# A change to a kernel

A Trainium2 kernel in raw Bass. Each change is traced through the code before it is run; then its result is given, and at the end why.

## The inputs

From the reference program:

~~~python
D_MODEL = 1024
BATCH = 1
SEQ = 1024
DEPTH = 1
SSM_GROUP = 16
SSM_GROUPS = 32
SSM_WIDTH = SSM_GROUP * SSM_GROUPS
SSM_STATE = 64
HEAD_DIM = 64
HEADS_PER_GROUP = 8
ATTN_PATTERNS = ((128, 1), (512, 4), (2048, 16))
N_ATTN_GROUPS = 3
ATTN_WIDTH = HEADS_PER_GROUP * HEAD_DIM
QKV_WIDTH = N_ATTN_GROUPS * ATTN_WIDTH
QBLK = 128
IN_WIDTH = SSM_WIDTH + 3 * QKV_WIDTH + 2 * D_MODEL
SPLIT_POINTS = (SSM_WIDTH, SSM_WIDTH + QKV_WIDTH, SSM_WIDTH + 2 * QKV_WIDTH,
                SSM_WIDTH + 3 * QKV_WIDTH, SSM_WIDTH + 3 * QKV_WIDTH + D_MODEL)
N_EXPERTS = 64
TOP_K = 8
N_EXPERT_GROUPS = 8
TOPK_GROUPS = 4
EXPERT_HIDDEN = 256
SHARED_HIDDEN = 256
ROUTED_SCALE = 2.5
DISPATCH_BLK = 128
LN_EPS = 1e-5
DEEPNORM_ALPHA = (2 * DEPTH) ** 0.25
DEEPNORM_BETA = (8 * DEPTH) ** -0.25
kernel_name = "s5_dilated_attn_gated_moe_deepnorm"
~~~

The reference program's inputs, by name, type and shape:

~~~text
x: float32 [1, 1024, 1024]
w_in: float32 [1, 1024, 7168]
b_in: float32 [1, 7168]
ssm_lam_re: float32 [1, 32, 64]
ssm_lam_im: float32 [1, 32, 64]
ssm_log_dt: float32 [1, 32]
ssm_b_re: float32 [1, 32, 64, 16]
ssm_b_im: float32 [1, 32, 64, 16]
ssm_c_re: float32 [1, 32, 16, 64]
ssm_c_im: float32 [1, 32, 16, 64]
ssm_d: float32 [1, 32, 16]
w_glu: float32 [1, 512, 512]
w_br_ssm: float32 [1, 512, 1024]
w_br_attn: float32 [1, 512, 1024]
w_out: float32 [1, 1024, 1024]
ln1_g: float32 [1, 1024]
ln1_b: float32 [1, 1024]
router_w: float32 [1, 1024, 64]
router_bias: float32 [1, 64]
exp_w_gate: float32 [1, 64, 1024, 256]
exp_w_up: float32 [1, 64, 1024, 256]
exp_w_down: float32 [1, 64, 256, 1024]
sh_w_gate: float32 [1, 1024, 256]
sh_w_up: float32 [1, 1024, 256]
sh_w_down: float32 [1, 256, 1024]
ln2_g: float32 [1, 1024]
ln2_b: float32 [1, 1024]
~~~

## The kernel

This version passes the check below. Parts that the changes do not touch are left out, as marked.

~~~python
from contextlib import ExitStack
import numpy as np
import concourse.bass as bass
from concourse import mybir
F32 = mybir.dt.float32
F32R = mybir.dt.float32r
BF16 = mybir.dt.bfloat16
FP16 = mybir.dt.float16
I32 = mybir.dt.int32
ALU = mybir.AluOpType
ACT = mybir.ActivationFunctionType
AX = mybir.AxisListType
P = 128
D = 1024
L = 1024
KD = D // P
NT = L // P
# ... lines 18 to 22 left out
NG, NH, DH = 3, 8, 64
HP = NH // 2
# ... lines 25 to 43 left out
        self.eng, self.sem, self.base, self.n = eng, sem, 0, 0
# ... lines 45 to 53 left out
        self.before, self.n, self.per_turn = self.base + self.n, 0, per_turn
# ... lines 55 to 61 left out
def mm3(eng, out, lh, ll, rh, rl, first, last):
    eng.matmul(out, lh, rh, start=first, stop=False, skip_group_check=True)
    eng.matmul(out, lh, rl, start=False, stop=False, skip_group_check=True)
    return eng.matmul(out, ll, rh, start=False, stop=last, skip_group_check=True)
# ... lines 66 to 77 left out
    def sem(self, name):
        self.sems.append(self.nc.alloc_semaphore(name))
        return self.sems[-1]
def constants(nc, m):
# ... lines 82 to 94 left out
    def write_masks(pool):
# ... lines 96 to 103 left out
        ch.do(pool.tensor_tensor(odd, odd, near, ALU.subtract))
# ... lines 105 to 157 left out
    for part in (6.28125, 1.9350051879882812e-3, 3.0199159819e-7):
# ... lines 159 to 173 left out
def s5_powers(pool, ch, t, pr, pi):
    pool.wait_ge(t["bar_ready"], 1)
    half = 1
    while half < T:
# ... lines 178 to 183 left out
        ch(pool.tensor_tensor(pr[:, :, new], wide[0], wide[1], ALU.subtract))
# ... lines 185 to 187 left out
class FirstWeights:
    RAW, WR, TURNS = 3, 2, NG * HP
    def __init__(self, m, io):
        self.raw = m.sb("w_raw_first", [P, 2048])
        self.hi, self.lo = m.sb("w_hi_first", [P, 1024], F32R), m.sb("w_lo_first", [P, 1024], F32R)
        self.v_raw = m.sb("v_w_raw", [P, self.RAW, 512])
        by_k = lambda t: t.rearrange("p (k n) -> p k n", k=KD)
        self.qk_raw, self.both = by_k(self.raw[:, 0:1024]), self.raw[:, 1024:2048].rearrange("p (a b) -> p a b", a=4)
        self.k_first = self.both.rearrange("p a (b c) -> p (a b) c", b=2)
        self.q_hi, self.q_lo = by_k(self.hi[:, :]), by_k(self.lo[:, :])
# ... lines 198 to 212 left out
    def split_hi(self, act):
        act.wait_ge(self.ld_qk, 16)
        act.activation(self.q_hi, self.qk_raw, ACT.Copy, scale=-LO).then_inc(self.hi_made, 1)
    def split_lo(self, dve):
        dve.wait_ge(self.hi_made, 1)
        dve.scalar_tensor_tensor(out=self.q_lo, in0=self.qk_raw, scalar=-LO, in1=self.q_hi.bitcast(F32),
                                 op0=ALU.mult, op1=ALU.subtract).then_inc(self.lo_made, 1)
def mixer_input(nc, m, cst, io, xT_hi, xT_lo, keep, scr, first):
    with ExitStack() as stack:
# ... lines 222 to 278 left out
        def split_hi(act, k):
# ... lines 280 to 282 left out
            act.activation(w_hi[:, k % WR, :], w_raw[:, k % RAW, :], ACT.Copy).then_inc(w_hi_made, 1)
# ... lines 284 to 287 left out
        def s5_inputs(dve, ch):
# ... lines 289 to 292 left out
            for o, x, y, op in ((par["fac_re"], less, lbi, ALU.add), (par["fac_im"], lbi, less, ALU.subtract)):
# ... lines 294 to 300 left out
            for part, op in enumerate((ALU.subtract, ALU.add)):
# ... lines 302 to 311 left out
        def s5_outputs(dve, ch, step):
# ... lines 313 to 321 left out
            elif part == 0:
                ch.do(dve.tensor_tensor(c_pow[:, 0], pp[0], pp[1], ALU.subtract))
            else:
                ch.do(dve.scalar_tensor_tensor(out=c_pow[:, 1], in0=pp[0], scalar=-1.0, in1=pp[1],
                                               op0=ALU.mult, op1=ALU.subtract))
# ... lines 327 to 393 left out
        def opening_tensor(pe, fill):
            for k in range(KD):
                hi_lo = ((xT_hi, w_hi, x_hi_made, w_hi_made), (xT_hi, w_lo, None, w_lo_made), (xT_lo, w_hi, x_lo_made, None))
# ... lines 397 to 408 left out
                for s in range(NT):
                    ins = mm3(pe, u_bank(s), xT_hi[:, k, s:L:NT], xT_lo[:, k, s:L:NT],
# ... lines 411 to 455 left out
        def opening_scalar(act):
# ... lines 457 to 459 left out
            def high(k):
                act.wait_ge(ld_x[k], 16)
                act.activation(xT_hi[:, k, :], x_cols[:, k, :], ACT.Copy).then_inc(x_hi_made, 1)
            def reversed_powers():
                act.wait_ge(pow_ready, 1)
                for n, name in enumerate(("re", "im")):
                    src = par["pow_" + name]
                    act.activation(par["rpow_" + name][:, :, :], src[:, :, T - 1::-1], ACT.Copy).then_inc(rpow_ready, 1)
                    for j in range(2):
                        sign = -1.0 if n and j else 1.0
                        act.activation(par["scan_fac"][:, n, PAIRS * j:PAIRS * j + PAIRS], src[:, :, T], ACT.Copy, scale=sign).then_inc(rpow_ready, 1)
# ... lines 471 to 483 left out
            def keep_states(it):
                act.wait_ge(v_done, it + 1)
                act.activation(keep["states"][:, :, 2 * it:2 * it + 2, 1:NCH + 1],
                               ps_v.rearrange("p a r k -> p r a k"), ACT.Copy).then_inc(v_copied, 1)
            def responses(it):
                act.wait_ge(turned, it + 1)
                act.activation(ut_of(it), ps_ut[it % 2], ACT.Copy).then_inc(copied_u, 1)
                if it:
                    keep_states(it - 1)
                act.activation(wt_stage[:, :, :, :], ps_wt[it % 2], ACT.Copy).then_inc(copied_w, 1)
                act.wait_ge(k_done, it + 1)
                act.activation(k_resp[:, 4 * it:4 * it + 4, :].rearrange("p (j r) c -> p r j c", r=2), ps_k[0:SSM_C], ACT.Copy).then_inc(k_copied, 1)
# ... lines 496 to 499 left out
        def opening_vector(dve):
            ch = Chain(dve, dve_ch)
            def split_lo(k):
                dve.wait_ge(w_hi_made, k + 1)
                dve.tensor_tensor(w_lo[:, k % WR, :], w_raw[:, k % RAW, :], w_hi[:, k % WR, :].bitcast(F32),
                                  ALU.subtract).then_inc(w_lo_made, 1)
# ... lines 506 to 508 left out
            def low(k):
                dve.wait_ge(x_hi_made, k + 1)
                dve.tensor_tensor(xT_lo[:, k, :], x_cols[:, k, :], xT_hi[:, k, :].bitcast(F32), ALU.subtract).then_inc(x_lo_made, 1)
# ... lines 512 to 536 left out
            def stage(it):
# ... lines 538 to 545 left out
                ch(dve.tensor_tensor(w_stage[:, it % 2, :, 0, :], w_prod[:, 0, :, :], w_prod[:, 1, :, :], ALU.subtract))
# ... lines 547 to 559 left out
class LateBuffers:
    def __init__(self, nc):
        with ExitStack() as stack:
            t = Memory(nc, stack)
            both = lambda name, k, n=P: [t.sb(f"{name}_{part}", [P, k, n], F32R) for part in ("hi", "lo")]
# ... lines 565 to 577 left out
            self.hi, self.lo = ([t_[part] for t_ in (gs, ga, bs, ba)] for part in range(2))
# ... lines 579 to 591 left out
def attention(nc, m, cst, io, xT_hi, xT_lo, keep, scr, first, late, merged, opening):
    with ExitStack() as stack:
# ... lines 594 to 596 left out
        NBLK, NU, TURNS = 8, 16, NG * HP
        GU = NU * HP
# ... lines 599 to 610 left out
        both = first.both
# ... lines 612 to 615 left out
        ps_all = a.ps("ps_mixer", [P, 8, 512])
# ... lines 617 to 634 left out
        y_raw, y_tok, y_T = keep["ut_all"], keep["u_tok"], merged[:, 0:4, :]
        HALVES = 2 * HP
        s5_op = first.v_raw[:, :, :].rearrange("p a b -> p (a b)").rearrange("p (j n) -> p j n", j=2)
        PAIR_AT = (7, 15, 19, 23, 27, 31, 33, 36, 38, 41, 44, 46, 49, 51, 53, 55)
        LATE = 16 * (HP - 1)
# ... lines 640 to 655 left out
        def block_cols(g, blk, before=False):
# ... lines 657 to 671 left out
        def width(w):
            h, blk, h2 = unit(w)
            return 256 if has_before(h // HP, blk) else P
# ... lines 675 to 683 left out
        def act_split_v(act, n):
# ... lines 685 to 690 left out
            act.activation(w_hi[:, n % WR, :], w_raw[:, n % RAW, :], ACT.Copy).then_inc(vw_hi_made, 1)
        def dve_split_v(dve, n):
            dve.wait_ge(vw_hi_made, n + 1)
            dve.tensor_tensor(w_lo[:, n % WR, :], w_raw[:, n % RAW, :], w_hi[:, n % WR, :].bitcast(F32),
                              ALU.subtract).then_inc(vw_lo_made, 1)
# ... lines 696 to 702 left out
        def pe_v_step(pe, g, half, k, banks):
            n = 2 * KD * g + KD * half + k
            pe.wait_ge(vw_lo_made, n + 1)
            for bank in banks:
                blk = 4 * half + bank
                if k == 0 and half:
                    pe.wait_ge(v_evac, NBLK * g + bank + 1)
                if k == 0 and not half and g:
                    if bank < 2:
                        pe.wait_ge(m_ready, GU * g - 1 + bank)
                    else:
                        pe.wait_ge((tc_even, tc_odd)[bank - 2], GU * g // 2)
                lhs = [tokens(x[:, k, :], g, blk) for x in (xT_hi, xT_lo)]
                ins = mm3(pe, ps_st[:, bank, :], lhs[0], lhs[1], w_hi[:, n % WR, :], w_lo[:, n % WR, :], k == 0, k == KD - 1)
# ... lines 717 to 741 left out
        def sp_turn(sp, h):
            for half in range(2):
# ... lines 744 to 748 left out
                sp_store(sp, h // HP, h % HP, half)
        def raw_of(n):
            return k_first if n == 1 else qk_raw
        def act_split(act, n):
# ... lines 753 to 759 left out
            act.activation(qk_hi[which], raw_of(n), ACT.Copy, scale=1.0 if which else -LO).then_inc(qk_hi_made, 1)
        def dve_split(dve, n):
            which = n % 2
            dve.wait_ge(qk_hi_made, n + 1)
            hi = qk_hi[which].bitcast(F32)
            if which:
                ins = dve.tensor_tensor(qk_lo[which], raw_of(n), hi, ALU.subtract)
            else:
                ins = dve.scalar_tensor_tensor(out=qk_lo[which], in0=raw_of(n), scalar=-LO, in1=hi, op0=ALU.mult, op1=ALU.subtract)
            ins.then_inc(qk_lo_made, 1)
        def pe_project(pe, step, h):
# ... lines 771 to 777 left out
            for k in (2 * part, 2 * part + 1):
                ins = mm3(pe, ps_p[:, half, :], qk_hi[which][:, k, :], qk_lo[which][:, k, :],
                          xT_hi[:, k, 512 * half:512 * half + 512], xT_lo[:, k, 512 * half:512 * half + 512],
# ... lines 781 to 786 left out
        def act_high(act, h, which, half):
            n, g, two = 4 * h + 2 * which + half, h // HP, (q_two, k_two)[which][h % 2]
# ... lines 789 to 799 left out
        def dve_low(dve, h, which, half):
            n, g, par = 4 * h + 2 * which + half, h // HP, h % 2
            for h2 in range(2):
# ... lines 803 to 806 left out
                dve.scalar_tensor_tensor(out=half_out(out, g, half), in0=half_in(ps_p[rows, half, :], g), scalar=bias_of(which, h, rows),
                                         in1=half_out(two[rows, :], g, half).bitcast(F32), op0=ALU.add, op1=ALU.subtract).then_inc(proj_lo, 1)
# ... lines 809 to 813 left out
        def pe_score(pe, w):
            h, blk, h2 = unit(w)
            g, par, before = h // HP, h % 2, has_before(h // HP, blk)
# ... lines 817 to 836 left out
        def pe_values(pe, w):
            h, blk, h2 = unit(w)
            g, hp = divmod(h, HP)
# ... lines 840 to 880 left out
        def dve_max(dve, w):
            h, blk, h2 = unit(w)
            g, n = h // HP, width(w)
            if w % NU % 8 == 0 and 0 < h <= 2 * HP:
                dve.wait_ge(stored[w % NU // 8], 16 * h)
            elif w % NU % 8 == 0 and h:
                dve.wait_ge(o_used, 2 * (h - 2 * HP - 1) + w % NU // 8 + 1)
# ... lines 888 to 904 left out
        def dve_units(dve, g, chw):
            for w in range(GU * g, GU * (g + 1) + 2):
# ... lines 907 to 934 left out
                if own and h % HP == HP - 1 and h + 1 < TURNS and u in (5, 8):
# ... lines 936 to 943 left out
        def act_turned(act, w):
# ... lines 945 to 948 left out
            act.activation(probs_T[:, 0, 0:n], ps_st[:, 2, 0:n], ACT.Copy).then_inc(tc_even, 1)
        def act_units(act, g):
            for w in range(GU * g, GU * (g + 1) + 1):
# ... lines 952 to 974 left out
                if own and h % HP == HP - 1 and h + 1 < TURNS and u in (4, 7):
                    act_split_v(act, 2 * KD * (g + 1) + u // 7)
        def half_of(n):
            hp, half = divmod(n, 2)
            return hp, half, NU * (2 * HP + hp) + 8 * (half + 1)
        def sp_load_prev(sp, n):
# ... lines 981 to 985 left out
            for g in range(NG - 1):
                for j in range(2):
                    sp.wait_ge(stored[j], 16 * (HP * g + hp + 1))
# ... lines 989 to 1027 left out
                                start=False, stop=(g2 == 1), skip_group_check=True)
            ins.then_inc(s5_done, 1)
        def dve_s5(dve, p):
            w = GU * (NG - 1) + PAIR_AT[p] - 2
            dve.wait_ge(s5_done, p + 1)
            dve.wait_ge(o_ready, w + 1)
            dve.tensor_copy(y_raw[:, 2 * P * p:2 * P * p + 2 * P], ps_o[:, w % 2, 2 * P:4 * P]).then_inc(s5_evac, 1)
        by_head = lambda t: t.rearrange("p b (h c) -> p b h c", c=ROW)
        by_group = lambda t: t.rearrange("p b g (h c) -> p b g h c", c=ROW)
        def weights(n):
            w = late.wts[:, n % 2, :]
            three = lambda at: w[:, at:at + 24].rearrange("p (b g h) -> p b g h", b=4, g=3)
            return three(0), three(24), three(48), three(72), w[:, 96:104].rearrange("p (b h) -> p b h", b=4), w[:, 104:112].rearrange("p (b h) -> p b h", b=4)
        def dve_shift(dve, ch, n):
            hp, half, units = half_of(n)
            shift, _, _, _, low, _ = weights(n)
            dve.wait_ge(ld_prev[n % 2], 32 * (n // 2 + 1))
            dve.wait_ge(m_ready, units)
            before, own = by_group(late.prev[:, n % 2])[:, :, :, :, DH + 1], by_head(o_stage[:, 4 * half:4 * half + 4, :])[:, :, :, DH + 1]
            ch.do(dve.tensor_tensor(low, before[:, :, 0], before[:, :, 1], ALU.min))
            ch.do(dve.tensor_tensor(low, low, own, ALU.min))
            ch(dve.tensor_tensor(shift[:, :, 0:2], before, low.unsqueeze(2).broadcast_to((P, 4, 2, 2)), ALU.subtract))
            dve.tensor_tensor(shift[:, :, 2], own, low, ALU.subtract).then_inc(shift_ready, 1)
        def act_shift(act, n):
            shift, raised, _, _, _, _ = weights(n)
            act.wait_ge(shift_ready, n + 1)
            if n:
                act.wait_ge(wts_ready, n)
            act.activation(raised.rearrange("p b g h -> p (b g h)"), shift.rearrange("p b g h -> p (b g h)"), ACT.Exp, scale=-1.0).then_inc(exp_ready, 1)
        def dve_weights(dve, ch, n):
            hp, half, units = half_of(n)
            _, raised, shares, wts, total, inverse = weights(n)
            before, own = by_group(late.prev[:, n % 2])[:, :, :, :, DH], by_head(o_stage[:, 4 * half:4 * half + 4, :])[:, :, :, DH]
            dve.wait_ge(exp_ready, n + 1)
            dve.wait_ge(p_ready, units)
            ch(dve.tensor_tensor(shares[:, :, 0:2], raised[:, :, 0:2], before, ALU.mult))
            ch.do(dve.tensor_tensor(shares[:, :, 2], raised[:, :, 2], own, ALU.mult))
            ch.do(dve.tensor_tensor(total, shares[:, :, 0], shares[:, :, 1], ALU.add))
            ch.do(dve.tensor_tensor(total, total, shares[:, :, 2], ALU.add))
            ch.do(dve.reciprocal(inverse, total))
            if n >= 2:
                dve.wait_ge(y_ready, n - 1)
            dve.tensor_tensor(wts, raised, inverse.unsqueeze(2).broadcast_to((P, 4, 3, 2)), ALU.mult).then_inc(wts_ready, 1)
        def pool_merge(pool, ch, n):
            hp, half, units = half_of(n)
            wts = weights(n)[3]
            prev, own = late.prev[:, n % 2], by_head(o_stage[:, 4 * half:4 * half + 4, :])[:, :, :, 0:DH]
            pool.wait_ge(wts_ready, n + 1)
            pool.wait_ge(o_evac, units)
            flat = prev.rearrange("p b g (h c) -> p b (g h) c", c=ROW)[:, :, :, 0:DH]
            ch.do(pool.tensor_tensor(own, own, wts[:, :, 2].unsqueeze(3).broadcast_to((P, 4, 2, DH)), ALU.mult))
            ch.do(pool.tensor_tensor(flat, flat, wts[:, :, 0:2].rearrange("p b g h -> p b (g h)").unsqueeze(3).broadcast_to((P, 4, 4, DH)), ALU.mult))
            ch.do(pool.tensor_tensor(flat[:, :, 0:2], flat[:, :, 0:2], own, ALU.add))
            pool.sem_inc(o_used, 1)
            ch.do(pool.tensor_tensor(flat[:, :, 0:2], flat[:, :, 0:2], flat[:, :, 2:4], ALU.add))
            pool.sem_inc(y_ready, 1)
        LAST_ORDER = (0, 1, 2, 3)
        NAMES = ("gs", "ga", "bs", "ba")
        KS, BANK = (KD, KD, 4, 4), (6, 4, 2, 0)
        raw, hi, lo, sig, bias = late.raw, late.hi, late.lo, late.sig, late.bias
        (y_hi, y_lo), (ya_hi, ya_lo) = late.y2, late.ya
        rhs = ((xT_hi, xT_lo), (xT_hi, xT_lo), late.y2, late.ya)
        ld_m, hi_made, lo_made, done = ([a.sem(f"m_{n}_{what}") for n in NAMES] for what in ("ld", "hi", "lo", "done"))
# ... lines 1091 to 1096 stand in the diff
        tile = lambda t, s: t[:, :, P * s:P * s + P]
        by_slot = lambda row, h: row.rearrange("p (t s) -> p s t", s=NT)[:, 4 * h:4 * h + 4, :]
        bank = lambda b: ps_all[:, b, :]
        four = lambda b: ps_all[:, b, :].rearrange("p (c t) -> p c t", c=4)
        part = lambda t, n: t[:, n % 4, 512 * (n // 4):512 * (n // 4) + 512]
        half = lambda h: slice(512 * h, 512 * h + 512)
        tokens_of_head = lambda t, hp, f: t[:, hp, half(f)]
        w_in = io["w_in"][0].rearrange("(q k) n -> q k n", k=KD)
        src = (lambda j: w_in[:, :, bass.ds(C_GS + P * j, P)], lambda j: w_in[:, :, bass.ds(C_GA + P * j, P)],
               lambda j: io["w_br_ssm"][0].rearrange("(c p) n -> p c n", p=P)[:, :, bass.ds(P * j, P)],
               lambda j: io["w_br_attn"][0].rearrange("(c p) n -> p c n", p=P)[:, :, bass.ds(P * j, P)])
        def sp_last_group(sp):
            for n in range(2):
                sp_load_prev(sp, n)
            for p in range(2):
                sp_load_op(sp, p)
            for w in range(GU):
                if w in (1, 9, 17, 25):
                    sp_load_qk(sp, 2 * TURNS - 4 + w // 8)
                if w == LATE - 15:
                    sp.wait_ge(qk_lo_made, 2 * TURNS)
                    load(sp, 0, 0)
                if w in PAIR_AT and PAIR_AT.index(w) + 2 < PAIRS:
                    sp_load_op(sp, PAIR_AT.index(w) + 2)
                if w == LATE:
                    sp.wait_ge(proj_done, 4 * TURNS)
                    sp.wait_ge(s_ready, NU * (TURNS - 1))
                    sp_load_glu(sp)
                if w == PAIR_AT[-1]:
                    sp.wait_ge(s5_done, PAIRS)
                    for n in (1, 2, 3):
                        load(sp, n, 0)
                if w % 8 == 6 and w >= 14:
                    n = w // 8 - 1
                    sp_store_y(sp, n)
                    if n + 2 < HALVES:
                        sp_load_prev(sp, n + 2)
            for i in range(2):
                sp_load_y(sp, i)
            sp_store_y(sp, HALVES - 1)
        def sp_load_glu(sp):
            w_d = io["w_glu"][0].rearrange("(c p) n -> p c n", p=P)
            for k in range(4):
                sp.dma_start(late.glu_raw[k], w_d[:, k, :]).then_inc(ld_glu, 16)
        def act_glu(act, k):
            if k == 0:
                act.wait_ge(ld_glu, 64)
            act.activation(late.glu_hi[:, k, :], late.glu_raw[k], ACT.Copy).then_inc(glu_hi_made, 1)
        def dve_glu(dve, k):
            dve.wait_ge(glu_hi_made, k + 1)
            dve.tensor_tensor(late.glu_lo[:, k, :], late.glu_raw[k], late.glu_hi[:, k, :].bitcast(F32), ALU.subtract).then_inc(glu_lo_made, 1)
        def load(sp, w, j):
            sp.dma_start(raw[w], src[w](j)).then_inc(ld_m[w], 16)
        def sp_load_y(sp, i):
            hp = LAST_ORDER[i]
            for j in range(2):
                sp.wait_ge(y_stored[j], 32 * (hp + 1))
            if i >= 2:
                sp.wait_ge(ya_turned, 2 * (i - 1))
            sp.dma_start(late.y_att[i % 2], scr["y"].rearrange("(p s) c -> p s c", s=NT)[:, :, P * hp:P * hp + P]).then_inc(ld_y[i % 2], 16)
        def sp_tail(sp):
            for w in (0, 1):
                sp.wait_ge(lo_made[w], 1)
                load(sp, w, 1)
            for i in (2, 3):
                sp_load_y(sp, i)
            for w in (2, 3):
                sp.wait_ge(lo_made[w], 1)
                load(sp, w, 1)
            for j in range(KD - 2):
                for w in range(4):
                    sp.wait_ge(lo_made[w], j + 2)
                    load(sp, w, j + 2)
        def turns(eng, turn):
            with eng.Fori(1, KD - 1) as j:
                turn(eng, j, True)
            turn(eng, KD - 1, False)
        def pe_product(pe, w, h):
            for k in range(KS[w]):
                ins = mm3(pe, bank(BANK[w] + h), hi[w][:, k, :], lo[w][:, k, :], rhs[w][0][:, k, half(h)], rhs[w][1][:, k, half(h)],
                          k == 0, k == KS[w] - 1)
            ins.then_inc(done[w], 1)
        def pe_turn(pe, j, more):
            for w in range(4):
                pe.wait_ge(lo_made[w], j + 1)
                pe.wait_ge(sig_made[w] if w < 2 else (prod_made, out_made)[w - 2], 2 * j)
                for h in range(2):
# ... lines 1184 to 1192 stand in the diff
        def pe_first_gate(pe, k):
            if k == 0:
                pe.wait_ge(lo_made[0], 1)
            for h in range(2):
                ins = mm3(pe, bank(BANK[0] + h), hi[0][:, k, :], lo[0][:, k, :], xT_hi[:, k, half(h)], xT_lo[:, k, half(h)], k == 0, k == KD - 1)
                if k == KD - 1:
                    ins.then_inc(done[0], 1)
        def pe_turn_slot(pe, s):
# ... lines 1201 to 1222 stand in the diff
                if n >= 2:
                    pe.wait_ge(z_sig, n - 1)
                c, cols = n % 4, half(n // 4)
                for k in range(4):
                    ins = mm3(pe, bank(2 + n % 2), late.glu_hi[:, k, P * c:P * c + P], late.glu_lo[:, k, P * c:P * c + P],
                              y_hi[:, k, cols], y_lo[:, k, cols], k == 0, k == 3)
                ins.then_inc(z_done, 1)
# ... lines 1230 to 1241 stand in the diff
                pe_product(pe, 3, h)
            turns(pe, pe_turn)
        def split_hi(act, w, n):
            act.wait_ge(ld_m[w], 16 * n)
            act.activation(hi[w][:, :, :], raw[w], ACT.Copy).then_inc(hi_made[w], 1)
        def split_lo(dve, w, n):
            dve.wait_ge(hi_made[w], n)
            dve.tensor_tensor(lo[w][:, :, :], raw[w], hi[w][:, :, :].bitcast(F32), ALU.subtract).then_inc(lo_made[w], 1)
        def act_gate(act, w, j, h):
            act.wait_ge(done[w], 2 * j + h + 1)
            act.activation(sig[:, w, half(h)], bank(BANK[w] + h), ACT.Sigmoid, bias=bias[:, w:w + 1]).then_inc(sig_made[w], 1)
        def act_turn(act, j, more):
            act.wait_ge(gate_bias_ready, j + 1)
            for w in range(4):
                if w < 2:
                    for h in range(2):
                        act.wait_ge(prod_made if w == 0 else added, 2 * j if w == 0 else j)
                        act_gate(act, w, j, h)
                if more:
                    act.wait_ge(done[w], 2 * j + 2)
                    split_hi(act, w, j + 2)
        def act_heads(act, i):
            hp = LAST_ORDER[i]
# ... lines 1265 to 1270 stand in the diff
            act.wait_ge(o_ready, GU * NG)
            for s in range(NT):
                act.activation(y_tok[:, s, :].rearrange("p (g c) -> p g c", c=SSM_C),
# ... lines 1274 to 1282 stand in the diff
                    act.activation(part(z_out, n), bank(2 + n % 2), ACT.Sigmoid).then_inc(z_sig, 1)
# ... lines 1284 to 1297 stand in the diff
                for h in range(2):
                    act_gate(act, w, 0, h)
            for w in (1, 2, 3):
                act.wait_ge(done[w], 2)
                split_hi(act, w, 2)
            turns(act, act_turn)
        def dve_heads(dve, i):
            hp = LAST_ORDER[i]
            for f in range(2):
                dve.wait_ge(ya_hi_made, 2 * i + f + 1)
                dve.tensor_tensor(tokens_of_head(ya_lo, hp, f), bank(f), tokens_of_head(ya_hi, hp, f).bitcast(F32), ALU.subtract).then_inc(ya_lo_made, 1)
        def dve_products(dve, j, more):
            whole = merged[:, bass.ds(j, 1), :].rearrange("p o t -> p (o t)")
            slots = lambda h: bank(h).rearrange("p (s t) -> p s t", s=4)
            dve.wait_ge(sig_made[0], 2 * j + 2)
            for h in range(2):
                dve.wait_ge(done[2], 2 * j + h + 1)
                out = merged[:, bass.ds(j, 1), :].rearrange("p o (t s) -> p (o s) t", s=NT)[:, 4 * h:4 * h + 4, :]
                dve.tensor_tensor(out, slots(BANK[2] + h), by_slot(sig[:, 0, :], h), ALU.mult).then_inc(prod_made, 1)
            if more:
                split_lo(dve, 2, j + 2)
            dve.wait_ge(sig_made[1], 2 * j + 2)
            for h in range(2):
                dve.wait_ge(done[3], 2 * j + h + 1)
                dve.tensor_tensor(by_slot(sig[:, 1, :], h), slots(BANK[3] + h), by_slot(sig[:, 1, :], h), ALU.mult).then_inc(out_made, 1)
            dve.wait_ge(out_made, 2 * j + 2)
            dve.wait_ge(prod_made, 2 * j + 2)
            dve.tensor_tensor(whole, whole, sig[:, 1, :], ALU.add).then_inc(added, 1)
            if more:
                split_lo(dve, 3, j + 2)
        def dve_turn(dve, j, more):
            for w in range(2):
                if more:
                    split_lo(dve, w, j + 2)
            dve_products(dve, j, more)
        def dve_tail(dve, chw):
            dve_weights(dve, chw, HALVES - 1)
            dve.wait_ge(gelu_made, NT)
# ... lines 1336 to 1356 stand in the diff
            turns(dve, dve_turn)
        with nc.Block() as block:
            @block.sync
            def _(sp):
                opening_sync(sp)
                sp_load_bias(sp, 0)
                sp_load_qk(sp, 2)
                for g in range(NG):
                    for n in range(2 * KD * g + RAW, 2 * KD * (g + 1)):
                        sp_load_v(sp, n)
                        if n == RAW:
                            sp_load_qk(sp, 3)
                    if g + 1 < NG:
                        sp_load_bias(sp, g + 1)
                        for n in range(2 * KD * (g + 1), 2 * KD * (g + 1) + RAW):
                            sp_load_v(sp, n)
                    if g < NG - 1:
                        for h in range(HP * g, HP * (g + 1)):
                            sp_turn(sp, h)
                            if h == 1:
                                sp_expand_k(sp)
                sp_last_group(sp)
                sp_tail(sp)
            @block.tensor
            def _(pe):
                def first_quarter(pe):
                    pe.wait_ge(first.u_evac, 3)
                    for step in range(4):
                        pe_project(pe, step, 0)
                opening_tensor(pe, first_quarter)
                pe.wait_ge(first.states_kept, SSM_G // 4)
                for step in range(4, 16):
                    pe_project(pe, step, 0)
                for g in range(NG):
                    pe_values_weights(pe, g)
                    if g == 0:
                        for step in range(EARLY):
                            pe_project(pe, step, 1)
                    pe_units(pe, g)
                pe_tail(pe)
            @block.scalar
            def _(act):
                opening_scalar(act)
                act_split(act, 1)
                for half in range(2):
                    act_high(act, 0, 0, half)
                act_split(act, 2)
                act_high(act, 0, 1, 0)
                for n in range(WR):
                    act_split_v(act, n)
                act_high(act, 0, 1, 1)
                for g in range(NG):
                    for n in range(2 * KD * g + WR, 2 * KD * (g + 1)):
                        act_split_v(act, n)
                    act_units(act, g)
                act_tail(act)
            @block.vector
            def _(dve):
                opening_vector(dve)
                chw = Chain(dve, wts_sem)
                dve.wait_ge(cst["ready"], 1)
                dve.wait_ge(first.ld_bias_T, 16)
                b_q = keep["bias_T"][:, C_Q // P:C_Q // P + TURNS]
# ... lines 1420 to 1445 left out
            def _(pool):
# ... lines 1447 to 1456 left out
                with pool.Fori(2, NCH + 1) as k:
                    ch.loop(k - 2, 4)
                    now = lambda lo, hi: st[:, lo:hi, bass.ds(k, 1)]
                    before = st[:, :, bass.ds(k - 1, 1)].rearrange("p a o -> p (a o)").unsqueeze(1).broadcast_to((P, 2, 2 * PAIRS))
                    col = lambda j, lo, hi: scan_prod[:, j, lo:hi].unsqueeze(2)
# ... lines 1462 to 1480 left out
class ItemRows:
    def __init__(self, m, merged, scr):
# ... lines 1483 to 1487 left out
        with ExitStack() as first:
            early = Memory(m.nc, first)
            self.act = [early.sb("act_" + n, [P, KD, L], F32R) for n in ("hi", "lo")]
# ... lines 1491 to 1543 left out
    def select(self, dve, chi, n, width):
        e = dve.value_load(self.item_e[0:1, bass.ds(n, 1)], min_val=0, max_val=NE - 1)
        chi.do(dve.tensor_tensor(self.place[:, :], self.pos_m[:, :, bass.ds(e, 1)].rearrange("p s o -> p (s o)"),
                                 self.item_base[:, bass.ds(n, 1)].broadcast_to((P, NT)), ALU.subtract))
# ... lines 1548 to 1572 left out
def project_and_route(nc, m, cst, io, merged, it, scr):
    with ExitStack() as stack:
# ... lines 1575 to 1591 left out
        hi, lo = [part_w(w_hi, i) for i in range(2)], [part_w(w_lo, i) for i in range(2)]
# ... lines 1593 to 1633 left out
        names = ("m_hi", "m_lo", "wo_hi", "wo_lo", "done", "read", "eps", "summed", "centred", "squared", "root", "ready",
# ... lines 1635 to 1638 left out
        (mh, ml, wh, wl, done, read, eps_ready, summed, centred, squared, root, ready,
# ... lines 1640 to 1714 left out
        def routing_pool(pool):
# ... lines 1716 to 1743 left out
            for n in range(3):
                ch.do(pool.tensor_copy(piece(n), rest[n]))
                if n < 2:
                    ch.do(pool.tensor_tensor(rest[n + 1], rest[n], piece(n), ALU.subtract))
# ... lines 1748 to 1754 left out
        def routing_tensor(pe):
            def product(s, j):
                pair = s if s < 4 else s % 2
                for hf in range(2):
                    ins = mm3(pe, ps[:, pair, hf, :], act_hi[:, j, P * s:P * s + P], act_lo[:, j, P * s:P * s + P],
                              w_hi[:, j, 512 * hf:512 * hf + 512], w_lo[:, j, 512 * hf:512 * hf + 512], j == 0, j == KD - 1)
                if j == KD - 1:
                    ins.then_inc(done, 1)
# ... lines 1763 to 1773 left out
            def logits(half):
# ... lines 1775 to 1779 left out
                for k in range(KD):
                    ins = mm3(pe, ps_l[0:NE, half, :], r_hi[:, k, :], r_lo[:, k, :], act_hi[:, k, cols], act_lo[:, k, cols],
                              k == 0, k == KD - 1)
                ins.then_inc(logits_done, 1)
            def gate_up(n, which=(0, 1)):
# ... lines 1785 to 1789 left out
                for w in which:
                    pe.wait_ge(sh_lo_made, w + 1)
                    for k in range(KD):
                        ins = mm3(pe, ps_s[:, 2 * (n % 2) + w, :], hi[w][:, k, P * c:P * c + P], lo[w][:, k, P * c:P * c + P],
# ... lines 1794 to 1796 left out
            def down(s):
# ... lines 1798 to 1800 left out
                for half in range(2):
                    for c in range(2):
                        ins = mm3(pe, ps_s[:, 2 * (s % 2) + half, :], h_hi[:, c, tile], h_lo[:, c, tile],
# ... lines 1804 to 1859 left out
        def routing_scalar(act):
            for j in range(KD):
                act.activation(tiles_of(act_hi[:, j, :]), tokens_of(merged[:, j, :]), ACT.Copy).then_inc(mh, 1)
                act.wait_ge(ld_w[j % 2], 16 * (j // 2 + 1))
                act.activation(w_hi[:, j, :], w_raw[:, j % 2, :], ACT.Copy).then_inc(wh, 1)
            act.wait_ge(ld_r, 16)
            act.activation(r_hi[:, :, :], r_raw[:, :, :], ACT.Copy).then_inc(r_hi_made, 1)
            act.wait_ge(eps_ready, 1)
            def statistics(s):
# ... lines 1869 to 1871 left out
                act.activation(junk[:, :], rows(s), ACT.Copy, accum_out=cell(s, SUM)).then_inc(summed, 1)
                act.wait_ge(summed, s + 1)
                act.activation(cell(s, NEG_MEAN), cell(s, SUM), ACT.Copy, scale=-1.0 / D).then_inc(centred, 1)
# ... lines 1875 to 1878 left out
            def rows_hi(s):
                for n in (2 * s, 2 * s + 1):
                    act.wait_ge(turned, n + 1)
                    if n == 0:
                        act.wait_ge(done, 4)
                    act.activation(act_hi[:, 4 * (n % 2):4 * (n % 2) + 4, P * s:P * s + P],
                                   ps_t[:, n % 2, :].rearrange("p (k t) -> p k t", k=4), ACT.Copy).then_inc(x_hi_made, 1)
            def split_hi(w, out, src, sem):
                act.wait_ge(sem, 16)
                act.activation(out, src, ACT.Copy).then_inc(sh_hi_made, 1)
# ... lines 1889 to 1898 left out
            split_hi(0, hi[0], raw[0], ld_sh[0])
# ... lines 1900 to 1905 left out
            act.activation(logits_T[:, 0:512], ps_l[0:NE, 0, :], ACT.Copy).then_inc(logits_copied, 1)
            rows_hi(7)
            split_hi(1, hi[1], raw[1], ld_sh[1])
            act.wait_ge(logits_done, 2)
            act.activation(logits_T[:, 512:1024], ps_l[0:NE, 1, :], ACT.Copy).then_inc(logits_copied, 1)
# ... lines 1911 to 1914 left out
            for n in range(4):
# ... lines 1916 to 1922 left out
                act.activation(h_hi[:, n // 2, 512 * (n % 2):512 * (n % 2) + 512], h[:, :], ACT.Copy).then_inc(h_hi_made, 1)
        def routing_vector(dve):
# ... lines 1925 to 1927 left out
            for j in range(KD):
                dve.wait_ge(mh, j + 1)
                tt(tiles_of(act_lo[:, j, :]), tokens_of(merged[:, j, :]), tiles_of(act_hi[:, j, :]).bitcast(F32), ALU.subtract).then_inc(ml, 1)
                dve.wait_ge(wh, j + 1)
                tt(w_lo[:, j, :], w_raw[:, j % 2, :], w_hi[:, j, :].bitcast(F32), ALU.subtract).then_inc(wl, 1)
            dve.wait_ge(r_hi_made, 1)
            tt(r_lo[:, :, :], r_raw[:, :, :], r_hi[:, :, :].bitcast(F32), ALU.subtract).then_inc(r_lo_made, 1)
            def residual(s):
                dve.wait_ge(ld_x[slot_of[s]], 16 * (1 + slot_of[:s].count(slot_of[s])))
                dve.wait_ge(done, s + 1)
# ... lines 1938 to 1953 left out
            def rows_lo(s):
                for n in (2 * s, 2 * s + 1):
                    dve.wait_ge(x_hi_made, n + 1)
                    out = lambda t: t[:, 4 * (n % 2):4 * (n % 2) + 4, P * s:P * s + P]
                    tt(out(act_lo), ps_t[:, n % 2, :].rearrange("p (k t) -> p k t", k=4), out(act_hi).bitcast(F32),
                       ALU.subtract).then_inc(x_lo_made, 1)
            def split_lo(w, out, src, high):
                dve.wait_ge(sh_hi_made, w + 1)
                tt(out, src, high.bitcast(F32), ALU.subtract).then_inc(sh_lo_made, 1)
# ... lines 1963 to 1983 left out
            split_lo(0, lo[0], raw[0], hi[0])
# ... lines 1985 to 1987 left out
            split_lo(1, lo[1], raw[1], hi[1])
            def share(n):
# ... lines 1990 to 1996 left out
                tt(h_lo[:, n // 2, cols], h[:, :], h_hi[:, n // 2, cols].bitcast(F32), ALU.subtract).then_inc(h_lo_made, 1)
# ... lines 1998 to 2045 left out
            ch(tt(kind[:, 0:NC], at_most[:, 0:NC], at_most[:, 1:NC + 1], ALU.subtract))
            ch(dve.tensor_reduce(cnt[:, 1:2], over[:, :], AX.X, ALU.add))
            ch.do(dve.tensor_reduce(kind[:, NC:NC + 1], big[:, :], AX.X, ALU.add))
            tt(kind[:, NC + 1:NC + 2], cnt[:, 1:2], kind[:, NC:NC + 1], ALU.subtract).then_inc(over_ready, 1)
# ... lines 2050 to 2064 left out
            ch.do(tt(where[:, 0:NC], upto[0:NE, :], sizes[0:NE, :], ALU.subtract))
# ... lines 2066 to 2073 left out
            ch(tt(where[:, NC:NC + 1], where[:, NC:NC + 1], where[:, NC + 1:NC + 2], ALU.subtract))
# ... lines 2075 to 2128 left out
def experts(nc, m, cst, io, scr, it, ln2, merged, out, routing):
    with ExitStack() as stack:
# ... lines 2131 to 2135 left out
        hi = [a.sb(f"w_hi_{j}", [P, 2048], F32R) for j in range(2)]
        lo = [a.sb(f"w_lo_{j}", [P, 2048], F32R) for j in range(2)]
# ... lines 2138 to 2148 left out
        (hi_made, lo_made, gu_done, silu_made, h_ready, h_hi_made, h_made, turned, x_by_act, x_by_dve, y_done, y_evac, idx_kept, dve_idx_sem) = (
            a.sem("ex_" + n) for n in
            ("hi", "lo", "gu", "silu", "h", "h_hi", "h_lo", "turned", "x_act", "x_dve", "y_done", "y_evac", "idx_kept", "dve_idx"))
        rest_done, rest_evac, rest_turned, rest_by_act = (a.sem("ex_rest_" + n) for n in ("done", "evac", "turned", "by_act"))
# ... lines 2153 to 2173 left out
        with nc.Block() as block:
# ... lines 2175 to 2238 left out
            def _(pe):
# ... lines 2240 to 2252 left out
                def turn(n, j, width, ahead1, ahead2, pair, rests):
# ... lines 2254 to 2283 left out
                    for half in range(2):
                        cols = slice(512 * half, 512 * half + 512)
                        for c in range(2):
                            if half == 0:
                                pe.wait_ge(h_made, 2 * n + c + 1)
                            ins = mm3(pe, ps_y[0:rows, half, :], h_hi[:, c, 0:rows], h_lo[:, c, 0:rows],
                                      d3(hi[j][:, :])[:, c, cols], d3(lo[j][:, :])[:, c, cols], c == 0, c == 1)
# ... lines 2291 to 2303 left out
            def _(act):
                routing_scalar(act)
                def split_hi(j, uses):
                    act.wait_ge(ld[j][DOWN], 16 * uses)
                    for piece in range(2):
                        act.activation(piece_of(hi[j], piece), piece_of(raw[j][DOWN], piece), ACT.Copy).then_inc(hi_made, 1)
                def rows_in(n, width):
                    act.wait_ge(turned, 2 * n + 1)
                    out, in_ = rows_piece(0, min(width, P))
                    act.activation(out, in_, ACT.Copy).then_inc(x_by_act, 1)
                    if width > P:
                        act.wait_ge(rest_turned, n + 1)
                        out, in_ = rest_piece(width)
                        act.activation(out, in_, ACT.Copy).then_inc(rest_by_act, 1)
                def turn(n, j, width, ahead1, pair, rests):
# ... lines 2319 to 2328 left out
                    if width > P:
                        act.wait_ge(rest_out[j], 16 * pair)
                        act.wait_ge(rest_done, n + 1)
                        act.activation(y_rest[j][:, :], ps_y[:, 2, 0:QD], ACT.Copy, scale=gate[j][:, 1:2]).then_inc(rest_evac, 1)
                    for half in range(2):
                        act.wait_ge(y_done, 2 * n + half + 1)
                        act.activation(y_main[j][0:rows, 512 * half:512 * half + 512], ps_y[0:rows, half, :], ACT.Copy,
# ... lines 2336 to 2347 left out
            def _(dve):
# ... lines 2349 to 2351 left out
                def split_lo(n, j):
                    for piece in range(2):
                        dve.wait_ge(hi_made, 2 * n + piece + 1)
                        tt(piece_of(lo[j], piece), piece_of(raw[j][DOWN], piece), piece_of(hi[j], piece).bitcast(F32),
                           ALU.subtract).then_inc(lo_made, 1)
# ... lines 2357 to 2369 left out
                def hidden(n, c, width):
# ... lines 2371 to 2377 left out
                    tt(h_lo[:, c, 0:rows], h[:, c, 0:rows], h_hi[:, c, 0:rows].bitcast(F32), ALU.subtract).then_inc(h_made, 1)
# ... lines 2379 to 2404 left out
class OutputNorm:
# ... lines 2406 to 2414 left out
    def part(self, s, j):
        return self.agg[:, s, j:j + 1]
# ... lines 2417 to 2424 left out
    def statistics(self, act):
        part, rows, junk = self.part, self.rows, self.junk
        act.wait_ge(self.eps_ready, 1)
        def total(s):
# ... lines 2429 to 2431 left out
            act.activation(junk, rows[:, s, :], ACT.Copy, accum_out=part(s, self.SUM)).then_inc(self.summed, 1)
        def centre(s):
            act.wait_ge(self.summed, s)
            act.activation(part(s, self.NEG_MEAN), part(s, self.SUM), ACT.Copy, scale=-1.0 / D).then_inc(self.centred, 1)
# ... lines 2436 to 2453 left out
        part, rows, ln2 = self.part, self.rows, self.ln2
# ... lines 2455 to 2474 left out
def hybrid_layer(nc, io, scr, out):
    with ExitStack() as stack:
# ... lines 2477 to 2479 left out
        with ExitStack() as mixer:
# ... lines 2481 to 2484 left out
            with ExitStack() as branches:
                b = Memory(nc, branches)
                xT_hi, xT_lo = b.sb("xT_hi", [P, KD, L], F32R), b.sb("xT_lo", [P, KD, L], F32R)
# ... lines 2488 to 2490 left out
                with ExitStack() as opening:
                    o = Memory(nc, opening)
                    first = FirstWeights(o, io)
                    parts = mixer_input(nc, o, cst, io, xT_hi, xT_lo, keep, scr, first)
                    attention(nc, o, cst, io, xT_hi, xT_lo, keep, scr, first, late, merged, parts)
# ... lines 2496 to 2534 left out
~~~

## The check

Each version is built for the chip and then run in the instruction-level simulator with its race detector on. The run must end, and the outputs must be finite and agree with the reference within bounds. A version can fail by a data race, a semaphore race, a deadlock, NaN or inf, wrong values, a read of memory that it has not written, or a refusal by the build. The simulator fills memory that was never written with NaN and refuses most reads of bytes that still belong to an earlier tile.

## Change 1, to the kernel above

~~~diff
--- before.py
+++ after.py
@@ -1091,6 +1091,7 @@
         gate_bias_ready, sig_made, prod_made, out_made, added = a.sem("m_gate_bias_ready"), [a.sem("m_sig0"), a.sem("m_sig1")], a.sem("m_prod_made"), a.sem("m_out"), a.sem("m_added")
         ld_glu, glu_hi_made, glu_lo_made = a.sem("ld_glu"), a.sem("glu_hi_made"), a.sem("glu_lo_made")
         gelu_made, y_turned, y_hi_made, y_lo_made = a.sem("gelu_made"), a.sem("y_turned"), a.sem("y_hi_made"), a.sem("y_lo_made")
+        y_odd_kept = a.sem("y_odd_kept")
         z_done, z_sig, y2_made, y2_hi_made, y2_split = (a.sem(n) for n in ("glu_z", "glu_sig", "glu_y2", "glu_y2_hi", "glu_y2_lo"))
         ld_y, ya_turned, ya_hi_made, ya_lo_made = [a.sem("ld_y0"), a.sem("ld_y1")], a.sem("ya_turned"), a.sem("ya_hi_made"), a.sem("ya_lo_made")
         z_out = y_tok.rearrange("p s c -> p (s c)").rearrange("p (k t) -> p k t", k=4)
@@ -1184,9 +1185,9 @@
                     pe_product(pe, w, h)
         def pe_turn_heads(pe, i):
             pe.wait_ge(ld_y[i % 2], 16 * (i // 2 + 1))
-            if i:
-                pe.wait_ge(ya_lo_made, 2 * i)
             for f in range(2):
+                if i:
+                    pe.wait_ge(ya_lo_made, 2 * (i - 1) + f + 1)
                 for c in range(4):
                     ins = pe.transpose(ps_all[:, f, P * c:P * c + P], late.y_att[i % 2][:, 4 * f + c, :], ident[:, :])
                 ins.then_inc(ya_turned, 1)
@@ -1201,22 +1202,26 @@
             pe.wait_ge(gelu_made, s + 1)
             if s >= 4:
                 pe.wait_ge(y_lo_made, s - 3)
+                if s % 2:
+                    pe.wait_ge(y_odd_kept, s // 2 - 1)
             for c in range(4):
                 ins = pe.transpose(ps_all[:, s % 4, P * c:P * c + P], y_tok[:, s, P * c:P * c + P], ident[:, :])
             ins.then_inc(y_turned, 1)
+        HELD = KD - 2
+        def pe_second_gate(pe, k, h):
+            ins = mm3(pe, bank(BANK[1] + h), hi[1][:, k, :], lo[1][:, k, :], xT_hi[:, k, half(h)], xT_lo[:, k, half(h)], k == 0, k == KD - 1)
+            if k == KD - 1:
+                ins.then_inc(done[1], 1)
         def pe_tail(pe):
             pe.wait_ge(lo_made[1], 1)
             pe.wait_ge(o_evac, GU * NG)
             pe.wait_ge(s5_evac, PAIRS)
             pe.wait_ge(m_ready, GU * NG)
-            for k in range(KD):
+            for k in range(HELD):
                 for h in range(2):
-                    ins = mm3(pe, bank(BANK[1] + h), hi[1][:, k, :], lo[1][:, k, :], xT_hi[:, k, half(h)], xT_lo[:, k, half(h)], k == 0, k == KD - 1)
-                    if k == KD - 1:
-                        ins.then_inc(done[1], 1)
-                if k >= 1:
-                    pe_turn_slot(pe, k - 1)
-            pe_turn_slot(pe, NT - 1)
+                    pe_second_gate(pe, k, h)
+                    if 1 <= 2 * k + h <= NT:
+                        pe_turn_slot(pe, 2 * k + h - 1)
             pe.wait_ge(glu_lo_made, 4)
             pe.wait_ge(y_lo_made, NT)
             for n in range(8):
@@ -1230,12 +1235,18 @@
                 if n == 1:
                     pe_turn_heads(pe, 0)
             pe.wait_ge(lo_made[2], 1)
+            pe.wait_ge(z_sig, 7)
+            pe.wait_ge(y2_split, 4)
+            pe_product(pe, 2, 0)
+            pe_turn_heads(pe, 1)
+            for k in range(HELD, KD):
+                for h in range(2):
+                    pe_second_gate(pe, k, h)
+            pe_turn_heads(pe, 2)
+            pe_turn_heads(pe, 3)
             pe.wait_ge(z_sig, 8)
-            for h in range(2):
-                pe.wait_ge(y2_split, 4 * h + 4)
-                pe_product(pe, 2, h)
-                pe_turn_heads(pe, h + 1)
-            pe_turn_heads(pe, 3)
+            pe.wait_ge(y2_split, 8)
+            pe_product(pe, 2, 1)
             pe.wait_ge(lo_made[3], 1)
             pe.wait_ge(ya_lo_made, 8)
             for h in range(2):
@@ -1265,6 +1276,7 @@
             for f in range(2):
                 act.wait_ge(ya_turned, 2 * i + f + 1)
                 act.activation(tokens_of_head(ya_hi, hp, f), bank(f), ACT.Copy).then_inc(ya_hi_made, 1)
+        SPLIT_AT = {4: (0, 1), 5: (2,), 6: (3,), 8: (4,), 9: (5,), 10: (6,), 11: (7,)}
         def act_tail(act):
             act_shift(act, HALVES - 1)
             act.wait_ge(s5_evac, PAIRS)
@@ -1274,9 +1286,12 @@
                                y_raw.rearrange("p (g t c) -> p t g c", t=T, c=SSM_C)[:, s], ACT.Gelu_apprx_tanh).then_inc(gelu_made, 1)
             act.wait_ge(s_ready, GU * NG)
             act.wait_ge(s5_done, PAIRS)
+            act.wait_ge(gelu_made, NT)
             for s in range(NT):
                 act.wait_ge(y_turned, s + 1)
                 act.activation(tile(y_hi, s), four(s % 4), ACT.Copy).then_inc(y_hi_made, 1)
+                if s % 2:
+                    act.activation(tile(y_T, s), four(s % 4), ACT.Copy).then_inc(y_odd_kept, 1)
             for n in range(12):
                 if n < 8:
                     act.wait_ge(z_done, n + 1)
@@ -1284,14 +1299,15 @@
                 if n == 2:
                     act.wait_ge(done[0], 2)
                     split_hi(act, 0, 2)
-                if n >= 4:
-                    if n == 8:
-                        act.wait_ge(z_done, 8)
-                    act.wait_ge(y2_made, n - 3)
-                    act.activation(part(y_hi, n - 4), part(y_T, n - 4), ACT.Copy).then_inc(y2_hi_made, 1)
+                for m in SPLIT_AT.get(n, ()):
+                    act.wait_ge(z_done, 4 if m < 4 else 8)
+                    act.wait_ge(y2_made, m + 1)
+                    act.activation(part(y_hi, m), part(y_T, m), ACT.Copy).then_inc(y2_hi_made, 1)
                 if n in (5, 7):
                     split_hi(act, 2 + n // 6, 1)
-            for i in range(HP):
+                if n == 7:
+                    act_heads(act, 0)
+            for i in range(1, HP):
                 act_heads(act, i)
             act.wait_ge(gate_bias_ready, 1)
             for w in range(2):
@@ -1336,21 +1352,25 @@
             dve.wait_ge(glu_lo_made, 4)
             for s in range(NT):
                 dve.wait_ge(y_hi_made, s + 1)
-                dve.tensor_copy(tile(y_T, s), four(s % 4))
+                if s % 2 == 0:
+                    dve.tensor_copy(tile(y_T, s), four(s % 4))
                 dve.tensor_tensor(tile(y_lo, s), four(s % 4), tile(y_hi, s).bitcast(F32), ALU.subtract).then_inc(y_lo_made, 1)
             dve.wait_ge(y_lo_made, NT)
+            dve.wait_ge(y_odd_kept, NT // 2)
             for n in range(12):
                 if n < 8:
                     dve.wait_ge(z_sig, n + 1)
                     dve.tensor_tensor(part(y_T, n), part(y_T, n), part(z_out, n), ALU.mult).then_inc(y2_made, 1)
                 if n == 2:
                     split_lo(dve, 0, 2)
-                if n >= 4:
-                    dve.wait_ge(y2_hi_made, n - 3)
-                    dve.tensor_tensor(part(y_lo, n - 4), part(y_T, n - 4), part(y_hi, n - 4).bitcast(F32), ALU.subtract).then_inc(y2_split, 1)
+                for m in SPLIT_AT.get(n, ()):
+                    dve.wait_ge(y2_hi_made, m + 1)
+                    dve.tensor_tensor(part(y_lo, m), part(y_T, m), part(y_hi, m).bitcast(F32), ALU.subtract).then_inc(y2_split, 1)
                 if n in (5, 7):
                     split_lo(dve, 2 + n // 6, 1)
-            for i in range(HP):
+                if n == 7:
+                    dve_heads(dve, 0)
+            for i in range(1, HP):
                 dve_heads(dve, i)
             split_lo(dve, 1, 2)
             dve_products(dve, 0, True)
~~~

### Trace

1. Hunks in order:
   - New semaphore `y_odd_kept`.
   - `pe_turn_heads`: the `ya_lo_made` wait moves into the `f` loop (banks 0, 1).
   - `pe_turn_slot`: odd `s >= 4` also waits on `y_odd_kept` (banks `s % 4`). The second gate (banks 4, 5) runs k = 0..5, with slot turns after each half.
   - The end of `pe_tail` is reordered: product 2 half 0 (bank 2), heads 1, gate k = 6, 7, heads 2 and 3, product 2 half 1 (bank 3).
   - ACT: a `SPLIT_AT` table, a self-wait on `gelu_made`, and the copy of odd slots into `y_T` with `y_odd_kept`. Splits are rescheduled and heads 0 moves to n = 7.
   - DVE: copies only even slots, waits `y_odd_kept` 4, and takes the same split and head schedule.

2. Head turns. For i = 1, f = 0 waits `ya_lo_made` 1 and f = 1 waits 2; for i = 3 they are 5 and 6. `dve_heads` increments once per bank in order f = 0, 1, after `ya_hi_made`, so each value means that bank was read by both ACT and DVE. The finer wait covers exactly the bank written.

3. Gate interleave. `1 <= 2 * k + h <= NT` gives slot 0 at (0,1), slot 1 at (1,0), a middle one, slot 3, at (2,0), and slot 7 at (4,0). All eight are turned once. Banks 4 and 5 keep an open accumulation from k = 0 to k = 7. The intervening outputs go to banks 0 to 3, and the Trainium skill's PSUM page confines a `first_mm` clear to its own bank and quadrants. Their `has_written` bits survive, and k = 6, 7 finish with `done[1]` reaching 2.

4. Reuse of banks inside the slot turns. Slot 4 writes bank 0 after `y_lo_made` 1, which follows both DVE reads and the ACT high read. Slot 5 writes bank 1 after `y_lo_made` 2 and `y_odd_kept` 5 // 2 - 1 = 1, the copy of slot 1. Slot 7 writes bank 3 after `y_lo_made` 4 and `y_odd_kept` 2, the copy of slot 3. Within the eight turns the counts are right.

5. Who reads an odd bank, and when? For s = 1, ACT runs:
   `act.activation(tile(y_hi, s), four(s % 4), ACT.Copy).then_inc(y_hi_made, 1)`
   and then
   `act.activation(tile(y_T, s), four(s % 4), ACT.Copy).then_inc(y_odd_kept, 1)`.
   DVE waits only `dve.wait_ge(y_hi_made, s + 1)` and, skipping its copy, at once reads `four(s % 4)` in the subtraction. `y_hi_made` = 2 releases DVE on bank 1 just as ACT begins its second read of bank 1. Nothing orders these two reads. The PSUM page counts ScalarE read against VectorE read on one bank and quadrant as a collision, on all four quadrants here. In the old code ACT read once and DVE read twice after the increment, so they were serial. The pattern recurs at s = 3, 5 and 7.

6. Is the last odd copy ordered before the bank is written again? Slot 7 is in bank 3. After the turns PE waits `glu_lo_made` 4 and `y_lo_made` NT = 8. Then n = 0 writes bank 2 and n = 1 writes `bank(2 + n % 2)` = bank 3. The `z_sig` wait exists only for `n >= 2`. `y_lo_made` 8 comes from DVE, which waited `y_hi_made` 8. That increment precedes ACT's `y_T` copy of slot 7. The largest `y_odd_kept` value PE ever waits for is 2, and this copy gives 4. So ACT's read of bank 3 and PE's matmul write into bank 3 have no chain between them.

7. Could another wait close it? DVE's `dve.wait_ge(y_odd_kept, NT // 2)` comes after its last `y_lo_made`, and its next signal is `y2_made`, on which PE does not wait before n = 1. ACT's own `z_sig` follows the copy but is required first at n = 2, for bank 2. The four k steps of n = 0 (twelve matmuls of 512 columns) give the copy time in practice, but elapsed time is no ordering. This stays open. Bank 1 for heads 0 is milder: slot 5's copy precedes slot 6's `y_hi` on ACT's FIFO queue, whose signal leads to `y_lo_made` 8.

8. `y_T` write by ACT. `merged[:, 0:4, :]` is SBUF and ACT may write it. Odd tiles are ACT's, even tiles DVE's, disjoint columns. DVE's multiply follows `y_odd_kept` 4, and ACT's later reads follow `y2_made`. The allocations around `merged` and the glu buffers are left out, so aliasing is not judged.

9. Rescheduled splits. At n = 4, m = 0, 1 need `z_done` 4 and `y2_made` 2, both already due. A middle one, n = 6, is m = 3 with `y2_made` 4. At n = 8, m = 4 needs `z_done` 8; the last, n = 11, is m = 7 with `y2_made` 8. All eight parts appear once. Half 0 of `y_hi` is overwritten only after products 0..3, and products 4..7 read half 1. No overlap.

10. Deadlock search. ACT and DVE take heads 0 at n = 7, and PE turned them after its n = 1. PE's product 2 half 0 needs `z_sig` 7, `y2_split` 4 (DVE n = 6) and `lo_made[2]` (n = 5), all reachable. Heads 1 need `ya_lo_made` 1 and 2 from n = 7. SP loads `y_att` for i = 2 after `ya_turned` 2 and for i = 3 after 4. Product half 1 waits `z_sig` 8 and `y2_split` 8, supplied without PE's later work. No cycle appears. Bank 2 for half 0 is free after `z_sig` 7, and bank 3 after `z_sig` 8.

11. Weighing. Semaphore counts, the gate accumulation and the values appear sound. Two unordered pairs remain: ACT and DVE reading the same odd bank together, met first at slot 1, and PE's n = 1 product writing bank 3 against ACT's unguarded copy of slot 7. Data would probably be right by timing, so a wrong-value outcome is less likely than a report from the race detector. The forecast is a data race on PSUM.

Verdict before the run: it fails with a data race (chance of passing: 8 in 100).

### Result

The version failed with a data race.

~~~text
PsumBankConflict: PSUM bank conflict (core 0): DVE READ(ps_mixer) and the earlier Activation READ(ps_mixer) both use PSUM bank 1, partitions 0-31, and nothing orders them: the earlier instruction is Activation instruction #539 and engine DVE is only synchronized with Activation instructions through #538.
Prior Instruction I-6771 : ACT Activation out=[dt.float32@merged_set+128:[[8192, 128], [1024, 4], [1, 128]]] in=[dt.float32@ps_mixer_set+512:[[4096, 128], [1, 512]], 0, 1, 0] func=ActivationFunctionType.Copy  update:S[y_odd_kept]++1
Current Instruction I-9096 : DVE TensorTensor wait:S[y_hi_made]>=2 out=[dt.float32r@y2_lo_set+128:[[4096, 128], [1024, 4], [1, 128]]] in=[dt.float32@ps_mixer_set+512:[[4096, 128], [1, 512]], dt.float32@y2_hi_set+128:[[4096, 128], [1024, 4], [1, 128]]] op=AluOpType.subtract  update:S[y_lo_made]++1
~~~

## Trying a fix

Step 5 found this: Activation #539 is slot 1's `y_odd_kept` copy, while DVE, released by `y_hi_made` 2, knows only #538. DVE must wait for each odd copy before subtracting. That also makes `y_lo_made` 8 cover slot 7's copy, closing step 6.

~~~diff
--- before.py
+++ after.py
@@ -1355,4 +1355,6 @@
                 if s % 2 == 0:
                     dve.tensor_copy(tile(y_T, s), four(s % 4))
+                else:
+                    dve.wait_ge(y_odd_kept, s // 2 + 1)
                 dve.tensor_tensor(tile(y_lo, s), four(s % 4), tile(y_hi, s).bitcast(F32), ALU.subtract).then_inc(y_lo_made, 1)
             dve.wait_ge(y_lo_made, NT)
~~~

Odd slots 1, 3, 5 and 7 now wait for counts 1 to 4, so both ACT reads precede the DVE read. `y_lo_made` 8 then stands behind every odd copy, before PE reuses bank 3. No cycle arises, because ACT's copy of a slot needs only that slot's turn and PE needs `y_lo_made` four slots back. What remains is a fault in the reordered heads and products, or aliasing in left-out lines. Chance of passing: 88 in 100.

The patched version passed the check.

The pass confirms that waiting for the odd copies cures the fault, as far as the simulator goes; the patched version was not run on a chip. It gives up only the colliding overlap of ACT's second read with DVE's subtraction. A new wait is not the only cure: a `y_T` copy placed before the instruction that increments `y_hi_made` would also order the two reads, since DVE already waits for that count. PE's own `y_odd_kept` wait is now redundant.

## Why change 1 failed

The deciding rule is in the Trainium skill's PSUM page: two engines in one bank and quadrant at once collide, even read against read. Before the change, ACT read each bank once, before its increment, and both DVE reads came after it. A chip would be exposed too: that page measures an error and mostly wrong data for colliding ScalarE and VectorE reads.

The trace in hindsight. Step 5 decided it, and its recurrence at s = 3, 5 and 7 holds, as do the waits in steps 2, 4, 9 and 10. In step 11, "Data would probably be right by timing" was a guess: `y_hi_made` releases DVE just as ACT goes on to its second read, and the PSUM page says that colliding reads mostly return wrong data.

The second fault, in step 6, is real by the code, but the failing run stopped before it, so no run showed it. In the patched version DVE waits for `y_odd_kept` 4 before the subtraction that brings `y_lo_made` to 8, so PE's n = 1 product comes after slot 7's copy. The pass supports steps 3, 9 and 10 as far as the simulator goes.

To carry over. When a PSUM read moves from the consumer engine to the producer engine, check that the increment that releases the other engine on that bank comes after it. A second read placed after that increment can collide with the other engine's read of the same bank and quadrant, even though both only read, unless a wait orders the two, in either order.
